# A change to a kernel

A Trainium2 kernel in Tile. Each change is traced through the code before it is run; then its result is given, and at the end why.

## The inputs

From the reference program:

~~~python
D_MODEL = 2048
BATCH = 1
SEQ = 256
DEPTH = 2
LRU_WIDTH = D_MODEL // 2
LRU_HEADS = 4
LRU_BLOCK = LRU_WIDTH // LRU_HEADS
CONV_WIDTH = 4
LRU_C = 8.0
HGRN_WIDTH = D_MODEL // 2
HGRN_EXPAND = 128
HGRN_HEADS = HGRN_WIDTH // HGRN_EXPAND
HGRN_HEAD_V = HGRN_WIDTH // HGRN_HEADS
HGRN_CHUNK = 64
ATTN_HEADS = 16
HEAD_DIM = D_MODEL // ATTN_HEADS
ROPE_DIM = HEAD_DIM // 4
ROPE_THETA = 500000.0
DILATED_GROUPS = ((128, 1), (512, 4), (2048, 16))
DSWA_BLOCK = 128
D_FF = 4 * D_MODEL
NORM_EPS = 1e-6
N_EVEN = (DEPTH + 1) // 2
N_ODD = DEPTH // 2
IN_SPLITS = (LRU_WIDTH, 2 * LRU_WIDTH, 2 * LRU_WIDTH + HGRN_WIDTH,
             2 * LRU_WIDTH + 2 * HGRN_WIDTH, 2 * LRU_WIDTH + 3 * HGRN_WIDTH)
IN_COLS = 2 * LRU_WIDTH + 4 * HGRN_WIDTH
kernel_name = 'hybrid_rglru_hgrn2_dilated_swa'
F32 = jnp.float32
~~~

The reference program's inputs, by name, type and shape:

~~~text
x: float32 [1, 256, 2048]
positions: int32 [1, 256]
norm_mix: float32 [2, 2048]
norm_mlp: float32 [2, 2048]
final_norm: float32 [2048]
rec_w_in: float32 [1, 2048, 6144]
rec_conv_w: float32 [1, 4, 1024]
rec_conv_b: float32 [1, 1024]
lru_w_a: float32 [1, 4, 256, 256]
lru_b_a: float32 [1, 1024]
lru_w_i: float32 [1, 4, 256, 256]
lru_b_i: float32 [1, 1024]
lru_lambda: float32 [1, 1024]
hgrn_lb_logits: float32 [3, 1024]
hgrn_g_norm: float32 [1, 1024]
rec_w_out: float32 [1, 2048, 2048]
attn_w_qkv: float32 [1, 2048, 6144]
attn_w_o: float32 [1, 2048, 2048]
mlp_w1: float32 [2, 2048, 8192]
mlp_w2: float32 [2, 8192, 2048]
~~~

## The kernel

This version passes the check below. Parts that the changes do not touch are left out, as marked.

~~~python
import math
from contextlib import ExitStack
import numpy as np
import concourse.bass as bass
import concourse.tile as tile
from concourse import mybir
from concourse._compat import with_exitstack
F32 = mybir.dt.float32
F32R = mybir.dt.float32r
BF16 = mybir.dt.bfloat16
I32 = mybir.dt.int32
I8 = mybir.dt.int8
AF = mybir.ActivationFunctionType
OP = mybir.AluOpType
AX = mybir.AxisListType
PSUM = bass.MemoryType.PSUM
P = 128
S = 256
D = 2048
KB = D // P
EPS = 1e-6
LEVELS = (1, 2, 4, 8, 16, 32, 64)
NLEV = len(LEVELS)
COLS = {}
# ... lines 25 to 30 left out
NCOL = _at
TC_ID, TC_LNC, TC_FREQ = 0, 128, 512
NTAB = 528
@with_exitstack
def trunk_kernel(ctx, tc, head, x, xtok, xback, cols, tab, masks, pos, fin, w_in, w_gate, w_out, w_qkv, w_o, w1, w2, out):
    nc = tc.nc
    pool = lambda name, bufs=1, **kw: ctx.enter_context(tc.tile_pool(name=name, bufs=bufs, **kw))
    nc.alloc_sbuf_tensor("arena", [P, RING * 2048], F32, side="right")
    base = nc.sbuf_top
    place = lambda name, dtype, n: nc.alloc_sbuf_tensor_at(f"{name}{n}", [P, 2048], dtype, offset=base + n * 8192)[:, :]
    ring = [(place("raw", F32, n), place("low", F32R, n)) for n in range(RING)]
    cst = pool("cst")
    act = pool("act")
    whi = pool("whi", 3)
    tmp = pool("tmp", 2)
    mixers = ExitStack()
    pmm = pool("pmm", 3, space=PSUM)
    psc = pool("psc", 1, space=PSUM)
    stream = lambda: tc.high_priority(offset=PRIO)
    urgent = lambda: tc.high_priority(offset=URGENT)
    class InOrder:
        on = False
        def __init__(self, engine):
            self.engine, self.last = engine, []
        def __getattr__(self, name):
            call = getattr(self.engine, name)
            def issue(*args, **kw):
                i = call(*args, **kw)
                if InOrder.on:
                    self.last = [after(i, self.last)]
                return i
            setattr(self, name, issue)
            return issue
    V, A, T = InOrder(nc.vector), InOrder(nc.scalar), nc.tensor
    xall = act.tile([P, KB * S], F32, name="xall")
    xres = xall.rearrange("p (j d) -> p j d", j=2)
    bufa = act.tile([P, KB, 2 * S], F32R, name="bufa")
    class Chunks:
        def __init__(self):
            self.tiles = [act.tile([P, 4, 2 * S], F32R, name=f"bufb{n}") for n in range(4)]
        def __getitem__(self, at):
            k = at[1]
            if isinstance(k, slice):
                n = k.start // 4
                k = slice(k.start - 4 * n, k.stop - 4 * n)
            else:
                n, k = divmod(k, 4)
            return self.tiles[n][(at[0], k) + tuple(at[2:])]
    bufb = Chunks()
    openers = ExitStack()
    opening = openers.enter_context(tc.tile_pool(name="opening", bufs=1))
    head_in = opening.tile([P, 8 * (S + 512) + P], F32, name="both_in")
# ... lines 83 to 85 left out
    x_in = opening.tile([P, 8, S], F32, name="x_in")
    units = []
    made = {}
    loads, casts = [], []
    def plan(src, n):
        units.extend((src, i) for i in range(n))
    wider = lambda src, i: src is w1 and i % 16 == 8 and i != 8
    order_of = lambda src, i: ORDERS[3 if wider(src, i) else 0 if src is w1 and i not in (0, 64) or src is w_o and not i
                                     else 2 if src is w2 and i == 120 else 1]
    def plan2(src, i):
        for what, u in order_of(src, i):
            units.append((src, None if u is None else i + u, what, i))
    for g, step in enumerate(ORDER.split()):
        if step[0] == "G":
            units.append((w_gate, int(step[1])))
        else:
            units.extend((w_in, 4 * PLACE[step] + i) for i in range(4))
    units.extend((w_out, 4 * n + g) for n in range(2) for g in (2, 3, 0, 1))
    plan2(w_out, 8)
# ... lines 105 to 114 left out
    at = [0, 0, 4]
    users = [-1] * RING
    def slot(user):
        assert users[0] < at[1]
        users[:] = users[1:] + [user]
        ring.append(ring.pop(0))
        return ring[-1]
    seeds = []
    class Weights:
        def __init__(self, raw, step=2048, lo=None):
            self.raw = raw and raw[0]
            self.hi = whi.tile([P, 2048], F32R, name="hi")
            self.lo = (lo or raw)[1]
            for at in range(0, 2048, step) if step else ():
                self.split(at, step)
        def split(self, at, n, w=None):
            h, l = self.part(at, n)
            if w is None:
                w = self.raw[:, at:at + n]
            elif len(w.shape) > 2:
                h, l = (t.rearrange("p (k c) -> p k c", c=512) for t in (h, l))
            casts[:] = [after(A.copy(h, w), seeds + casts)]
            def low():
                i = V.tensor_tensor(l, w, h.bitcast(F32), OP.subtract)
                self.ins = getattr(i, "ins", i)
            if InOrder.on and ticks:
                lows.append(low)
            else:
                low()
        def part(self, at, n):
            return self.hi[:, at:at + n], self.lo[:, at:at + n]
    def fetch():
        u = at[0]
        if u >= len(units):
            return
        at[0] += 1
        src, i = units[u][:2]
        while at[2] <= u:
            reserve()
        with stream():
            held.update(have.pop(u))
            if len(units[u]) > 2:
                combine(u, *units[u])
                return
            made[u] = Weights(held["w"], 2048 if src is w_in else 1024)
    held, have, queue = {}, {}, []
    def needed(u):
        what, then = ((units[v][2:3] or (None,))[0] if v < len(units) else None for v in (u, u + 1))
        return {"t1": 2, "e2": 2, "e3": 0}.get(what, 1) + (then == "t2")
    def reserve():
        u = at[2]
        if u >= len(units):
            return
        at[2] += 1
        got = have[u] = {}
        src, i, what, i0 = (units[u] + (None, None))[:4]
        def load(name, j, home=None, user=u):
            got[name] = slot(user) if home is None else (home.tile([P, 2048], F32, name="bufb2" if home is act else name),)
            queue[:] = [after(nc.sync.dma_start(got[name][0], src[j]), queue)]
            return queue
        with stream():
            if what is None:
                loads[:] = load("w", i)
            elif what == "t1":
                load("t1", i, both)
                load("a", i0, None, next(v for v in range(u, len(units)) if units[v][2] == "a"))
            elif what == "e2":
                load(what, i, None, next(v for v in range(u, len(units)) if units[v][2] == "e3"))
            elif what in ("n", "d"):
                load(what, i)
            elif what == "e1":
                load("e1", i, act)
            if what is not None and what[0] in "te" and what != "e3":
                got["lo"] = slot(u)
            if u + 1 < len(units) and units[u + 1][2:3] == ("t2",):
                load("c", i0 + 5, None, u + 2)
    turned_h = []
    first_sum = []
    def combine(u, src, i, what, i0):
        def add(to, x, y):
            return V.tensor_tensor(held[to][0], held[x][0], held[y][0], OP.add)
        if what == "t1":
            held["s"] = (both.tile([P, 2048], F32, name="s"),)
            i = add("s", "a", "t1")
            first_sum[:] = [after(i, [])]
            if src is w_qkv and i0 == 8:
                after(i, [made[u - 1].ins.name])
        def make(step=2048):
            if what[0] == "e":
                make_more(u, src, what, i0)
                return
            made[u] = Weights(held[{"t1": "s", "t2": "s", "t3": "t1", "t4": "s"}.get(what, what)], step,
                              held["lo"] if what[0] == "t" else None)
        if what == "n" and src is w2 and i0 % 16 == 0 and i == i0 + 6:
            make()
            for name in turned_h:
                tc.add_manual_dep(made[u].ins, name, NOSYNC, reason="order on one engine")
            return
        ahead = units[u + 1][2:3] if u + 1 < len(units) else ()
        if ahead == ("t2",):
            nc.gpsimd.dma_start(held["t1"][0], src[i0 + 5], accum_op=OP.add)
            if (src is w2 and (i0 == LATE_SUM or i0 % 16 == 0)) or (src is w1 and i0 == 64):
                make()
                after(add("s", "s", "c"), [made[u].ins.name])
                return
            add("s", "s", "c")
        make()
        if what == "c":
            nc.gpsimd.dma_start(held["s"][0], src[i0 + 1], accum_op=OP.add)
    def make_more(u, src, what, i0):
        made[u] = Weights(None, 0, held["e2" if what == "e3" else "lo"])
        more, = held["e1"]
        sums_, other = more[:, :1024], more[:, 1024:]
        if what == "e1":
            made[u].split(0, 1024, sums_)
            V.tensor_tensor(sums_, sums_, other, OP.add)
            made[u].split(1024, 1024, sums_)
            nc.gpsimd.dma_start(other, src[i0 + 6][:, :1024], accum_op=OP.add)
        elif what == "e2":
            raw = held["e2"][0]
            V.tensor_tensor(sums_, sums_, raw[:, :1024], OP.add)
            made[u].split(1024, 1024, raw[:, :1024])
            made[u].split(0, 1024, sums_)
            nc.gpsimd.dma_start(sums_, src[i0 + 6][:, 1024:], accum_op=OP.add)
        elif what == "e3":
            made[u].split(0, 1024, other)
            made[u].split(1024, 1024, held["e2"][0][:, 1024:])
        else:
            made[u].split(0, 1024, sums_)
    def fetch_first():
        for u in range(4):
            at[0] += 1
            if u < 2:
                made[u] = Weights(None, 0, slot(u))
                m = u + 1
                for k in range(4 * u, 4 * u + 4, m):
                    piece = slice(at_head(k), at_head(k + m) if k else S + 512 + KB)
                    nc.sync.dma_start(head_in[:, piece], head[:, piece])
                    for i in range(k, k + m):
                        args = (bufa[:, i], block_in(i)[:, :S], gains0[:, i:i + 1])
                        if i:
                            split_to(*args)
                        else:
                            V.tensor_scalar(bufa[:, 0, :S], block_in(0)[:, :S], gains0[:, :1], None, op0=OP.mult)
                        made[u].split((i - 4 * u) * 512, 512, block_in(i)[:, None, S:])
                        if not i:
                            low_to(*args)
                continue
            src, i = units[u]
            made[u] = Weights(slot(u), 0)
            r = made[u].raw
            nc.sync.dma_start(x_in[:, 4 * u - 8:4 * u - 4], x[:, 4 * u - 8:4 * u - 4])
            n = 1024 if u == 2 else 2048
            for m in range(0, 2048, n):
                nc.sync.dma_start(r[:, m:m + n], src[i][:, m:m + n])
            step = 1 if u == 2 else 2
            for m in range(0, 4, step):
                for k in range(4 * u + m, 4 * u + m + step):
                    args = (bufa[:, k], x_in[:, k - 8], gains0[:, k:k + 1])
                    after(high_to(*args), casts if u == 3 else ())
                    low_to(*args)
                made[u].split(512 * m, 512 * step)
    ticks, lanes, lows = [], {}, []
    def settle():
        with stream():
            while lows:
                lows.pop(0)()
    def unit(src, i):
        settle()
        u = at[1]
        assert units[u][0] is src and units[u][1] in (None, i), (u, i)
        at[1] += 1
        if u + 2 >= at[0]:
            fetch()
        while (src is not w_in and at[2] < len(units) and at[2] <= u + (3 if units[at[2]][0] is w_out else 5)
               and users[needed(at[2]) - 1] < u):
            reserve()
        return made.pop(u)
    chain = []
    def mm(*args, **kw):
        chain[:] = [after(T.matmul(*args, **kw), chain)]
    def turn(out_, in_):
        chain[:] = [after(T.transpose(out_, in_, ident), chain)]
    later, turns, steps = [], [], []
    def flush(due=None):
        todo = later[:due]
        del later[:due]
        for f in todo:
            f()
    def turn_some(age=2):
        for t in turns:
            t[0] += 1
        for _ in range(2):
            if turns and turns[0][0] >= age:
                turns.pop(0)[1]()
    def after(ins, names):
        ins = getattr(ins, "ins", ins)
        for n in names:
            tc.add_manual_dep(ins, n, NOSYNC, reason="order on one engine")
        return ins.name
    tables = {AF.Exp: 0, AF.Tanh: 0, AF.Sigmoid: 1, AF.Sqrt: 2, AF.Sin: 3, AF.Abs_reciprocal_sqrt: 4}
    luts = {"kind": None, "now": [], "before": []}
    spare = cst.tile([P, 1], F32, name="spare")
    def lut(out_, in_, func, **kw):
        i = A.activation(out_, in_, func, **kw)
        if luts["kind"] != tables[func]:
            luts.update(kind=tables[func], before=luts["now"], now=[])
        luts["now"].append(after(i, luts["now"][:1] or luts["before"]))
        return i
    def direct(p, w, jobs):
        for blk, mov, first, last in jobs:
            h, l = w.part(blk * P, P)
            mm(p, h, mov[:, :S], start=first, stop=False)
            mm(p, h, mov[:, S:], start=False, stop=False)
            mm(p, l, mov[:, :S], start=False, stop=last)
    def split_to(dst, src, gain=None):
        if gain is None:
            h, l = dst[..., :S], dst[..., S:]
            A.copy(h, src)
            V.tensor_tensor(l, src, h.bitcast(F32), OP.subtract)
        else:
            high_to(dst, src, gain)
            low_to(dst, src, gain)
    def high_to(dst, src, gain):
        return A.activation(dst[:, :S], src, AF.Copy, scale=gain)
    def low_to(dst, src, gain):
        V.scalar_tensor_tensor(dst[:, S:], src, gain, dst[:, :S].bitcast(F32), op0=OP.mult, op1=OP.subtract)
    c_ = cst.tile([P, NCOL + 34], F32, name="c_")[:, :NCOL]
    col = lambda n, i=0, w=1: c_[:, COLS[n][0] + i:COLS[n][0] + i + w]
    ones = tmp.tile([P, ONES], F32, name="nr", bufs=1)[:, :P]
    V.memset(ones, 1.0)
    lut(spare, ones[:, :1], AF.Exp)
    warm = psc.tile([P, P], F32, name="po", bufs=1)
    for _ in range(WARM):
        T.matmul(warm, ones, ones, start=True, stop=True)
    with tc.high_priority():
        fetch_first()
        nc.sync.dma_start(c_, cols)
    opened = [made[3].ins.name]
    tab_ = cst.tile([P, NTAB], F32, name="tab_")
    msk = cst.tile([P, NLEV + 2, P], I8, name="msk")
    ident = tab_[:, TC_ID:TC_ID + P]
    lnc = tab_[:, TC_LNC:TC_LNC + 384]
    epsc = cst.tile([P, 1], F32, name="epsc")
    V.memset(epsc, EPS)
    class Norm:
        def __init__(self, next=True):
            self.next = next
            self.ss = tmp.tile([P, 2, 4], F32, name="ss", bufs=2)
        def add(self, j, n, at=0, m=512, to=None):
            q = tmp.tile([P, S], F32, name="z").bitcast(BF16)
            A.activation(q[:, :m], xres[:, j, n * 512 + at:n * 512 + at + m], AF.Square,
                         accum_out=self.ss[:, j, n:n + 1] if to is None else to)
        def mean(self):
            m = tmp.tile([P, 2], F32, name="nm2", bufs=2)
            V.tensor_reduce(m, self.ss, AX.X, OP.add)
            V.tensor_scalar(m, m, 1.0 / D, EPS, op0=OP.mult, op1=OP.add)
            return m
        def inv_mean(self):
            m = self.mean()
            V.reciprocal(m, m)
            return m
    def rstd(nrm):
        r = tmp.tile([P, 2], F32, name="nr2", bufs=2)
        rsqrt(r, nrm.mean(), 2)
        return r
    def rsqrt(r, v, n):
        t = tmp.tile([P, n], F32, name=f"rs{n}", bufs=2)
        V.tensor_scalar(t.bitcast(I32), v.bitcast(I32), 1, None, op0=OP.logical_shift_right)
        V.tensor_scalar(r.bitcast(I32), t.bitcast(I32), -1.0, float(0x5F3759DF), op0=OP.mult, op1=OP.add)
        for _ in range(3):
            V.tensor_tensor(t, r, r, OP.mult)
            V.scalar_tensor_tensor(t, t, -0.5, v, op0=OP.mult, op1=OP.mult)
            V.scalar_tensor_tensor(r, t, 1.5, r, op0=OP.add, op1=OP.mult)
    def tokens(src, i0, mov, kgs=(0, 1, 2, 3), by_k=False, behind=(), then=()):
        ps = [pmm.tile([P, 512], F32, name="p") for _ in range(2)]
        for g in kgs:
            w = unit(src, i0 + g)
            opens, ends = g == kgs[0], g == kgs[-1]
            hi, lo = ([t[:, i * 512:i * 512 + 512] for i in range(4)] for t in (w.hi, w.lo))
            xs = lambda i, j, at=0: mov[:, 4 * g + i, at + j * P:at + j * P + P]
            if by_k:
                for i in range(4):
                    if ends and i == 1:
                        chain.extend(behind)
                    if src is w_in and not ends:
                        parts = [(j, *p) for p in ((0, hi[i]), (S, hi[i]), (0, lo[i])) for j in range(2)]
                    else:
                        parts = [(j, *p) for j in range(2) for p in ((0, hi[i]), (0, lo[i]), (S, hi[i]))]
                        if opens and not i:
                            parts.insert(1, parts.pop(3))
                    for n, (j, at_, w_) in enumerate(parts):
                        mm(ps[j], xs(i, j, at_), w_, start=opens and not i and at_ == 0 and w_ is hi[0],
                           stop=ends and i == 3 and not any(p[0] == j for p in parts[n + 1:]))
                    if i % 2 and ticks:
                        tick(ticks.pop(0))
            else:
                for j in range(2):
                    if ends and not j:
                        chain.extend(behind)
                    parts = [(i, *p) for i in range(4) for p in ((0, hi[i]), (S, hi[i]))]
                    parts += [(i, 0, lo[i]) for i in range(4)]
                    for n, (i, at_, w_) in enumerate(parts):
                        mm(ps[j], xs(i, j, at_), w_, start=opens and not n, stop=ends and n == 11)
                    if ticks:
                        tick(ticks.pop(0))
# ... lines 421 to 426 left out
    def tick(which):
        for name in which.strip("."):
            if name not in "ab":
                settle()
            with urgent():
                while lanes[name] and next(lanes[name][0], True):
                    lanes[name].pop(0)
        settle()
    def tokens_group(step, rt=None, by_k=False, behind=()):
        ticks[:] = TICKS.get(step, "").split()
        ps = tokens(w_in, 4 * PLACE[step], bufa, by_k=by_k)
        v = vgs.tile([P, 2, 512], F32, name="tk", bufs=7)
        with urgent():
            for j in range(2):
                after(A.activation(v[:, j], ps[j], AF.Copy, scale=1.0 if rt is None else rt[:, j:j + 1]), behind)
        return v
    openers.close()
    vgs = mixers.enter_context(tc.tile_pool(name="vgs", bufs=1))
    wk = mixers.enter_context(tc.tile_pool(name="wk", bufs=2))
    fetch()
    halfs = [after(nc.sync.dma_start(xres[:, 0], xtok[:, 0]), loads)]
    m = tmp.tile([P, 2], F32, name="nm2", bufs=2)
    squares = act.tile([P, 8, S], F32, name="bufb3")
    def square(j):
        q = squares[:, 4 * j:4 * j + 4].rearrange("p m s -> p (m s)").bitcast(BF16)
        return after(A.activation(q, xres[:, j], AF.Square, accum_out=m[:, j:j + 1]), casts[-1:] if j else [])
# ... lines 453 to 459 left out
    rt = tmp.tile([P, 2], F32, name="nr2", bufs=2)
# ... lines 461 to 463 left out
    sp = cst.tile([P, 8], F32, name="sp")
    lam = col("lam", 0, 8)
    e1 = cst.tile([P, 8], F32, name="e1")
    e2 = cst.tile([P, 8], F32, name="e2")
    e3 = cst.tile([P, 8], F32, name="e3")
    after(V.scalar_tensor_tensor(e1, lam, -1.0, lam, op0=OP.mult, op1=OP.min), opened)
    lut(e1, e1, AF.Exp)
    V.tensor_scalar(e2, e1, 2.0, None, op0=OP.add)
# ... lines 472 to 480 left out
    V.scalar_tensor_tensor(sp, e3, 2.0, sp, op0=OP.mult, op1=OP.add)
    sp8 = cst.tile([P, 8], F32, name="sp8")
    V.tensor_scalar(sp8, sp, -8.0, None, op0=OP.mult)
    sp4 = cst.tile([P, 8], F32, name="sp4")
    V.tensor_scalar(sp4, sp, -4.0, None, op0=OP.mult)
    lb = cst.tile([P, 8], F32, name="lb")
    omlb = cst.tile([P, 8], F32, name="omlb")
    ex = cst.tile([P, 24], F32, name="ex")
# ... lines 489 to 500 left out
    def rotary():
        room = wk.tile([P, 128], F32, name="room", bufs=1)
# ... lines 503 to 505 left out
        cosT, sinT = (cst.tile([P, 2, 32], F32, name=name) for name in ("cosT", "sinT"))
# ... lines 507 to 510 left out
        MAGIC = 12582912.0
        V.tensor_scalar(cos, ang, 1.0 / (2.0 * math.pi), None, op0=OP.mult)
        V.tensor_scalar(cos, cos, MAGIC, None, op0=OP.add)
        V.tensor_scalar(cos, cos, MAGIC, None, op0=OP.subtract)
# ... lines 515 to 519 left out
        PI = float(np.nextafter(np.float32(math.pi), np.float32(0)))
# ... lines 521 to 533 left out
    def turned(name, tiles, at, back=False):
        p = psc.tile([P, 2, S], F32, name=name, bufs=2 if name == "pl" else 1)
        for i, (z, m) in enumerate(zip(tiles, at)):
            for j in range(2):
                to = p[:, i, j * P:j * P + P]
                turn(to[:, ::-1] if back and j else to, z[:, j, m * P:m * P + P])
        return p
    def hgrn(c2):
        g, at = c2 // 2, 2 * (c2 % 2)
        bank = "pt" if at else "pd"
        heads = (2 * c2, 2 * c2 + 1)
        slot = 2048 * (c2 % 2)
# ... lines 546 to 563 left out
        kc = wk.tile([P, 2, P], F32, name="kc", bufs=2)
        def gather(c):
            pairs_ = lambda t: t.rearrange("p h (n two c) -> p h n two c", two=2, c=c)
            for j in range(2):
                A.copy(pairs_(kc)[:, :, :, j], pairs_(keys[j])[:, :, :, j])
        yield
        st = wk.tile([P, 2, 3, P], F32, name="st", bufs=2)
        own = st[:, :, :2]
        V.tensor_tensor(own, queries, view(qk, 2 * S, (S, 2), (P - 2 * S, 2), (1, P)), OP.mult)
        high, low = (bufb.tiles[2][:, at + part].rearrange("p (h j s) -> p h j s", h=2, j=2) for part in range(2))
# ... lines 574 to 578 left out
        near = wk.tile([P, 2, 2, P], F32R, name="near", bufs=2)
# ... lines 580 to 584 left out
        while True:
            yield
            if c == 1:
                pd = psc.tile([P, 2, 2, P], F32, name=bank, bufs=1)
            pl = psc.tile([P, 2, P], F32, name="pl", bufs=2)
# ... lines 590 to 621 left out
        po = psc.tile([P, 2, 2, P], F32, name=bank, bufs=1)
# ... lines 623 to 627 left out
        if not at:
            roots[g] = wk.tile([P, 8], F32, name="hs", bufs=2)
        o = wk.tile([P, 2, 2, P], F32, name="ho", bufs=4)
# ... lines 631 to 637 left out
    def finish(g, half):
        if not half:
            hs = roots[g]
            V.tensor_scalar(hs, hs, 1.0 / P, EPS, op0=OP.mult, op1=OP.add)
            roots[g] = wk.tile([P, 8], F32, name="hr", bufs=2)
# ... lines 643 to 645 left out
        for at in pair_:
            o, z = outs[4 * g + at], done[f"g{g}"][:, :, at * P:at * P + P]
            s = tmp.tile([P, S], F32, name="z").rearrange("p (j c) -> p j c", j=2)
# ... lines 649 to 655 left out
        if g and not half:
            bufb.tiles[3] = act.tile([P, 4, 2 * S], F32R, name="bufb3")
        for step in (high_to, low_to):
# ... lines 659 to 661 left out
    xc = wk.tile([P, 8, S], F32, name="xc", bufs=1)
    ones_r = wk.tile([P, P], F32R, name="ones_r", bufs=1)
    A.activation(ones_r, ident, AF.Identity, scale=0.0, bias=1.0)
    def lru_in(n, half):
        b0 = 4 * n + 2 * half
        p = turned("po", [done[f"x{n}"]] * 2, (2 * half, 2 * half + 1), back=True)
        for i in range(2):
            b = b0 + i
            A.activation(xc[:, b], p[:, i], AF.Identity, bias=col("conv_b", b), scale=col("conv_w", 24 + b))
            for t in range(3):
                V.scalar_tensor_tensor(xc[:, b, 3 - t:], p[:, i, :S - 3 + t], col("conv_w", 8 * t + b),
                                       xc[:, b, 3 - t:], op0=OP.mult, op1=OP.add)
            yield
        split_to(bufb[:, b0:b0 + 2], xc[:, b0:b0 + 2])
        yield
    def lru_gates(gp):
        w = unit(w_gate, gp)
        room = rooms[gp] = act.tile([P, 8, S], F32, name="bufb3")
        for m in range(4):
            b = 4 * gp + m
            p = psc.tile([P, 512], F32, name="pl", bufs=2) if m % 2 else pmm.tile([P, 512], F32, name="p")
            for gate in range(2):
                direct(p[:, gate * S:gate * S + S], w,
                       [(gate * 8 + 2 * m + k, bufb[:, (b // 2) * 2 + k], k == 0, k == 1) for k in range(2)])
            with urgent():
                for gate, bname in enumerate(("b_a", "b_i")):
                    lut(room[:, 4 * gate + m], p[:, gate * S:gate * S + S], AF.Sigmoid, bias=col(bname, b))
# ... lines 689 to 709 left out
    def lru_gelu(n):
        y = done[f"y{n}"]
        q = outs[f"y{n}"] = vgs.tile([P, 2, 512], F32, name="tk", bufs=7)
        for j in range(2):
            A.activation(q[:, j], y[:, j], AF.Square, scale=math.sqrt(0.044715))
            V.scalar_tensor_tensor(q[:, j], q[:, j], 1.0, y[:, j], op0=OP.add, op1=OP.mult)
            lut(q[:, j], q[:, j], AF.Sigmoid, scale=2.0 * math.sqrt(2.0 / math.pi))
            V.tensor_tensor(y[:, j], y[:, j], q[:, j], OP.mult)
            yield
    def lru_out(n, half):
        b0 = 4 * n + 2 * half
        p = turned("pt" if half else "pd", [done[f"y{n}"]] * 2, (2 * half, 2 * half + 1), back=True)
        z = outs[f"y{n}"][:, half].rearrange("p (i s) -> p i s", i=2)
        V.tensor_tensor(z, p, xc[:, b0:b0 + 2], OP.mult)
        split_to(bufb[:, b0:b0 + 2], z)
        yield
    def reload():
        for j in range(2):
            nc.sync.dma_start(xres[:, j], xtok[:, j])
# ... lines 729 to 734 left out
    for step in ORDER.split()[1:]:
# ... lines 736 to 741 left out
    both = formx = pair = formh = None
    pairs = ExitStack()
    def open_pairs(layer):
        pool_ = pairs.enter_context(tc.tile_pool(name=f"pair{layer}", bufs=1))
        return pool_, pool_.tile([P, 4, 2, 512], F32R, name="formh")
    def close_mixers():
        nonlocal both, formx, pair, formh
        mixers.close()
        both = ctx.enter_context(tc.tile_pool(name="both", bufs=1))
        formx = both.tile([P, 4, 2, 512], F32R, name="formx")
        pair, formh = open_pairs(0)
# ... lines 753 to 755 left out
    def split_part(dst, at, src):
        h, l = dst[:, at:at + P], dst[:, S + at:S + at + P]
        A.copy(h, src)
        V.tensor_tensor(l, src, h.bitcast(F32), OP.subtract)
    def part_forms(f, k, m, at, src):
        hi, lo = (f[:, k:k + m, h].rearrange("p m (f c) -> p m f c", f=4)[:, :, at] for h in range(2))
        A.copy(hi, src)
        V.tensor_tensor(lo, src, hi.bitcast(F32), OP.subtract)
    def combos(s1, s2, s3, s4, a11, a21, a12, a22):
        V.tensor_tensor(s1, a21, a22, OP.subtract)
        V.tensor_tensor(s3, a11, a21, OP.subtract)
        V.tensor_tensor(s2, s1, a11, OP.subtract)
        V.tensor_tensor(s4, a12, s2, OP.add)
    def add_res(ps, n, nrm, scale=None):
        at = slice(n * 512, n * 512 + 512)
        with urgent():
            for j in range(2):
                V.scalar_tensor_tensor(xres[:, j, at], ps[j], 1.0 if scale is None else scale[:, j:j + 1],
                                       xres[:, j, at], op0=OP.mult, op1=OP.add)
                if nrm:
                    nrm.add(j, n)
    def to_features(n, gname, forms=None):
        def work(half):
            k = 4 * n + 2 * half
            with urgent():
                p = psc.tile([P, 2, S], F32, name="pl", bufs=2)
# ... lines 782 to 788 left out
                z = pair.tile([P, 2, 2, P], F32, name="y4" if half else "y21")
# ... lines 790 to 800 left out
    def mixed_forms(m):
        z = pair.tile([P, 2, 2, P], F32, name="y1", bufs=2)
        b = bufb[:, 2 * m:2 * m + 2].bitcast(F32)
        V.tensor_tensor(z.rearrange("p i j c -> p i (j c)"), b[..., :S], b[..., S:], OP.add)
        a11, a21, a12, a22 = (z[:, i, j] for i in range(2) for j in range(2))
        combos(a22, a11, a21, a12, a11, a21, a12, a22)
        part_forms(formh, m, 1, slice(0, 4), z.rearrange("p i j (one c) -> p one (i j) c", one=1))
    def more_forms(m):
        z = pair.tile([P, 2, 2, P], F32, name="y1", bufs=2)
        b = bufa[:, 8 + 2 * m:10 + 2 * m].bitcast(F32)
        V.tensor_tensor(z.rearrange("p i j c -> p i (j c)"), b[..., :S], b[..., S:], OP.add)
        a11, a21, a12, a22 = (z[:, i, j] for i in range(2) for j in range(2))
        combos(a22, a11, a21, a12, a11, a21, a12, a22)
        src = z.rearrange("p i j c -> p (i j) c")
        homes = [(bufb.tiles[n][:, 0:4:2], src[:, 2 * n:2 * n + 2]) for n in range(2)] if m else [(bufa[:, 0:8:2], src)]
        for home, v in homes:
            A.copy(home[..., P:S], v)
        for home, v in homes:
            V.tensor_tensor(home[..., S + P:], v, home[..., P:S].bitcast(F32), OP.subtract)
    def out_project(src, gname, kgs=None):
        nrm = Norm()
        if src is w_out:
            for n in range(2):
                then = (((), (), (0,), (1,)), ((2,), (3,), (), ()))[n]
                add_res(tokens(src, 4 * n, bufb, kgs, then=then), n, nrm)
                to_features(n, gname, formx)
            second(0, 2, nrm, 1.0, -1.0, lambda n: to_features(n, gname, None), None, src)
        else:
            for n0 in (0, 2):
                second(0, n0, nrm, 1.0, -1.0, lambda n, n0=n0: to_features(n, gname, None if n0 else formh), None, src)
        return nrm
    def blocks(src, i0, n0, mov, forms, events, final):
# ... lines 833 to 841 left out
        alpha, delta, gamma = (pmm.tile([P, 512], F32, name="p") for _ in range(3))
        beta = psc.tile([P, 512], F32, name=("pd" if i0 % 16 else "pt") if src is w_qkv else "po" if n0 else "pt" if src is w_o else "pd", bufs=1)
        bank = {"a": beta, "t1": alpha, "t2": beta, "c": alpha, "t3": beta, "d": gamma, "t4": beta}
        sums = {(0, 0): gamma, (0, 1): beta, (1, 0): alpha, (1, 1): delta}
        opened = []
        def more(f, i):
            home = bufb if i else bufa
            return [home[:, 2 * f, at:at + P] for at in (P, S + P)]
        extra = {"e1": ((alpha, 1024, lambda i: more(3, i)), (beta, 0, lambda i: plain(0, 8 + 2 * i))),
                 "e2": ((alpha, 1024, lambda i: more(2, i)), (beta, 0, lambda i: more(0, i))),
                 "e3": ((beta, 0, lambda i: more(1, i)), (gamma, 1024, lambda i: plain(0, 9 + 2 * i))),
                 "e4": ((beta, 0, lambda i: plain(1, 9 + 2 * i)),)}
        def times(bank, w, get, at=0, m=512, out_=None, terms=4):
            out_ = bank if out_ is None else out_
            parts = [(i, k, 0) for i in range(terms) for k in range(2)] + [(i, 0, 1) for i in range(terms)]
            for n, (i, k, low) in enumerate(parts):
                mm(out_, get(i)[k], w.part(i * 512 + at, m)[low], start=not any(b is bank for b in opened),
                   stop=n == 3 * terms - 1, skip_group_check=True)
                opened.append(bank)
        def seed(to, bank):
            with urgent():
                seeds[:] = [after(A.copy(to, bank), [])]
            opened.append(to)
# ... lines 865 to 868 left out
        def finish_sums(m):
            for at in ((n, j) for n in range(2) for j in range(2)):
                if ends[at] == m:
                    final(*at, sums[at])
        for m, (what, u) in enumerate(order):
# ... lines 874 to 878 left out
            elif what == "t4" and src is w2 and i0 + 4 * n0 == 120:
                times(beta, w, side[what], 0, S, beta[:, :S])
                final(0, 1, beta)
                rest = psc.tile([P, 512], F32, name="pt", bufs=1)
# ... lines 883 to 907 left out
    def to_h(n, tiles):
        def work():
            ps = []
            turned_h.clear()
            for y in tiles:
                ps.append(psc.tile([P, 4, P], F32, name="pl", bufs=2))
# ... lines 914 to 933 left out
    def first(i0, n0):
        keep, tiles = {}, {}
        def u2(bank):
            with urgent():
                keep["y2"] = pair.tile([P, 512], F32, name="y2")
                A.copy(keep["y2"], bank)
        def relu2(n, j, y, src):
            A.activation(y, src, AF.Relu)
            A.activation(y, y, AF.Square)
            tiles[n, j] = y
            if (n, 1 - j) in tiles:
                to_h(n0 + n, (tiles[n, 0], tiles[n, 1]))
        def u3(bank):
            with urgent():
                y = keep["y4"]
                V.tensor_tensor(y, y, bank, OP.subtract)
                relu2(1, 1, y, y)
        def final(n, j, bank):
            with urgent():
                if (n, j) == (1, 1):
                    keep["y4"] = pair.tile([P, 512], F32, name="y4")
                    A.copy(keep["y4"], bank)
                elif not n:
                    y = pair.tile([P, 512], F32, name="y21" if j else "y1", bufs=1 if j else 2)
                    relu2(0, j, y, bank)
                else:
                    y = keep["y2"]
                    V.tensor_tensor(y, bank, y, OP.subtract)
                    relu2(n, j, y, y)
        blocks(w1, i0, n0, bufa, formx, {"t2": u2, "t3": u3}, final)
        if n0:
            bufb.tiles[2] = act.tile([P, 4, 2 * S], F32R, name="bufb2")
    def second(i0, n0, nrm, r2, r2n, done, gains, src=w2):
        def to_x(bank, j, n, r, last):
            at = slice(n * 512, n * 512 + 512)
            with urgent():
                r = r if isinstance(r, float) else r[:, j:j + 1]
                V.scalar_tensor_tensor(xres[:, j, at], bank, r, xres[:, j, at], op0=OP.mult, op1=OP.add)
                if nrm and last:
                    nrm.add(j, n, 0, S if ending and (j, n) == (1, LAST) else 512)
        ending = nrm and not nrm.next
        ends = {}
        def rest(bank):
            x_ = xres[:, 1, LAST * 512 + S:LAST * 512 + 512]
            with urgent():
                V.scalar_tensor_tensor(x_, bank, r2[:, 1:2], x_, op0=OP.mult, op1=OP.add)
                q = tmp.tile([P, S], F32, name="z")
                V.scalar_tensor_tensor(q, x_, 1.0, x_, op0=OP.mult, op1=OP.mult, accum_out=nrm.rest)
        if ending and n0:
            nrm.rest = tmp.tile([P, 2], F32, name="r2n", bufs=2)[:, :1]
            ends["rest"] = rest
        def u2(bank):
            to_x(bank, 0, n0 + 1, r2n, False)
            if gains:
                gains()
        def u3(bank):
            to_x(bank, 1, n0 + 1, r2n, True)
            done(n0 + 1)
# ... lines 992 to 995 left out
    def mlp(layer, nrm, nxt, gname):
        fing = []
        def gains():
            for n, name in enumerate(("y1", "y1", "y2", "y4")):
                fing.append(pair.tile([P, 512], F32, name=name, bufs=2 if n < 2 else 1))
                nc.gpsimd.dma_start(fing[n], bass.AP(tensor=fin.tensor, offset=fin.offset + 512 * n,
                                                     ap=[[0, P], [1, 512]]))
        r2 = nrm.inv_mean()
        r2n = tmp.tile([P, 2], F32, name="r2n", bufs=2)
# ... lines 1005 to 1008 left out
        for q in range(4):
            ends = nxt if q == 3 else None
            def done(n):
# ... lines 1012 to 1015 left out
                elif n != LAST:
                    def gain(n=n, at=slice(n * 512, n * 512 + 512)):
                        for j in range(2):
                            V.tensor_tensor(xres[:, j, at], xres[:, j, at], fing[n], OP.mult)
# ... lines 1020 to 1033 left out
    vgs = mixers.enter_context(tc.tile_pool(name="vgs1", bufs=1))
    wk = mixers.enter_context(tc.tile_pool(name="wk2", bufs=2))
    def rope(t):
        t = t.rearrange("p j (h d) -> p j h d", d=P)
        a = tmp.tile([P, S], F32, name="z").rearrange("p (j h d) -> p j h d", j=2, h=4)
        cos, sin = (angles[name][:, :, None, :] for name in ("cos", "sin"))
        for half in range(2):
            at, other = (slice(16 * h, 16 * h + 16) for h in (half, 1 - half))
            V.tensor_tensor(a[..., at], t[..., other], sin[..., at].to_broadcast([P, 2, 4, 16]), OP.mult)
        t = t[..., :32]
        V.tensor_tensor(t, t, cos.to_broadcast([P, 2, 4, 32]), OP.mult)
        V.tensor_tensor(t, t, a, OP.add)
    def other_forms():
        part_forms(formx, 0, 4, slice(1, 3), sums.rearrange("p m (f c) -> p m f c", f=4)[:, :, 1:3])
    def columns(i0, name, bufs, turned=False, behind=lambda: None):
        v = vgs.tile([P, 2, 2, 512], F32, name=name, bufs=bufs)
        early = i0 == 0
        def hold(n, j, bank, scale=True):
            with urgent():
                if scale:
                    A.activation(v[:, j, n], bank, AF.Copy, scale=rt[:, j:j + 1])
                else:
                    A.copy(v[:, j, n], bank)
        def add(j, bank, r, op):
            with urgent():
                if early:
                    args = (v[:, j, 1], bank) if j else (bank, v[:, j, 1])
                    i = V.tensor_tensor(v[:, j, 1], *args, OP.subtract)
                    A.activation(v[:, j, 1], v[:, j, 1], AF.Copy, scale=rt[:, j:j + 1])
                else:
                    i = V.scalar_tensor_tensor(v[:, j, 1], bank, r[:, j:j + 1], v[:, j, 1], op0=OP.mult, op1=op)
                lastv[:] = [after(i, [])]
        def final(n, j, bank):
            if (n, j) == (1, 0):
                add(0, bank, rt, OP.subtract)
            else:
                hold(n, j, bank, not (early and n))
# ... lines 1071 to 1078 left out
    def attend(hd, z):
        qk = room[:, hd % 3]
        q, k = qk[:, :S], qk[:, S:]
        at = slice((hd % 4) * P, (hd % 4) * P + P)
        def turned():
            with urgent():
                p = psc.tile([P, 512], F32, name="pl", bufs=2)
                for n in range(2):
                    for j in range(2):
                        turn(p[:, n * S + j * P:n * S + j * P + P], z[:, j, n, at])
                A.copy(qk, p)
        def scores():
            with urgent():
                ps_ = psc.tile([P, 384], F32, name="pl", bufs=2)
                mm(ps_[:, :P], q[:, :P], k[:, :P], start=True, stop=True)
                mm(ps_[:, P:], q[:, P:], k, start=True, stop=True)
                s = wk.tile([P, 384], F32, name="as", bufs=2)
                V.scalar_tensor_tensor(s, ps_, P ** -0.5, lnc, op0=OP.mult, op1=OP.add)
                nm = wk.tile([P, 2], F32, name="nm", bufs=2)
                ll = wk.tile([P, 2], F32, name="ll", bufs=2)
# ... lines 1099 to 1106 left out
        def weights():
            s = made_s.pop(hd)
            with urgent():
                pt = psc.tile([P, 384], F32, name="pl", bufs=2)
# ... lines 1111 to 1114 left out
                else:
                    if hd % 4 == 0:
                        held_t[hd // 4] = vgs.tile([P, 4, 512], F32, name="qk", bufs=2)
# ... lines 1118 to 1120 left out
        def mixed(name="po", bufs=1):
            vg, st = vgroups[hd // 8], made_t.pop(hd)
            if hd == 8:
                bufb.tiles[2] = act.tile([P, 4, 2 * S], F32R, name="bufb2")
            if hd == 12:
                bufb.tiles[3] = act.tile([P, 4, 2 * S], F32R, name="bufb3")
            vs = slice((hd % 8) * P, (hd % 8) * P + P)
            with urgent():
                po = psc.tile([P, S], F32, name=name, bufs=bufs)
# ... lines 1130 to 1145 left out
    room = act.tile([P, 4, 512], F32, name="bufb3")
    sums = act.tile([P, 4, 2 * S], F32, name="bufb2")
    with urgent():
        rt = rstd(nx1)
        rtn = tmp.tile([P, 2], F32, name="r2n", bufs=2)
# ... lines 1151 to 1166 left out
    def handover():
        nonlocal pair, formh
        mixers.close()
        pair, formh = open_pairs(1)
# ... lines 1171 to 1179 left out
    with urgent():
        for j in range(2):
            m = tmp.tile([P, 1], F32, name="fm", bufs=2)
            r = tmp.tile([P, 1], F32, name="fr", bufs=2)
            t = tmp.tile([P, 1], F32, name="ft", bufs=2)
# ... lines 1185 to 1193 left out
            h = tmp.tile([P, 2], F32, name="nr2", bufs=2)[:, :1]
# ... lines 1195 to 1199 left out
        for j in range(2):
            def scale(e, n, at=0, w=512, gain=False):
                x_ = xres[:, j, n * 512 + at:n * 512 + at + w]
                if gain:
                    V.scalar_tensor_tensor(x_, x_, rr[j], fing[n][:, at:at + w], op0=OP.mult, op1=OP.mult)
                elif e is A:
                    A.activation(x_, x_, AF.Copy, scale=rr[j])
                else:
                    V.tensor_scalar(x_, x_, rr[j], None, op0=OP.mult)
            def store(e, first, last):
                at = slice(first, last)
                e.dma_start(out[:, j, at], xres[:, j, at])
# ... lines 1212 to 1229 left out
LAST = 2
LATE_SUM = 56
PRIO = 150
RING = 6
URGENT = 400
ORDER = "v0 x0 x1 q0 G0 f0 q1 f1 G1 v1 g0 y0 g1 y1"
TICKS = {
# ... lines 1237 to 1248 left out
PLACE = {step: n for n, step in enumerate(step for step in ORDER.split() if step[0] != "G")}
WARM = 10
ONES = 240
PLACES = ((2, 3, 5, 6), (2, 5, 8, 9), (3, 7, 10, 11), (4, 9, 12, 13))
LAST_HEAD = (4, 8, 11, 13)
LINE = 64
SCRATCH = 4096
_A = (("t1", 4), ("a", 0))
_B = (("t2", 5), ("c", None))
_C = (("t3", None), ("d", 1), ("n", 2), ("t4", None), ("n", 3))
_E = (("e1", 2),) + _A + (("n", 7), ("e2", 6)) + _B + (("e3", None), ("t3", None), ("d", 1), ("e4", None), ("n", 3), ("t4", None))
ORDERS = (_A + (("n", 6),) + _B + (("n", 7),) + _C, _A + (("n", 7),) + _B + (("n", 6),) + _C,
          _A + (("n", 7),) + _B + (("n", 6), ("t3", None), ("d", 1), ("n", 2), ("n", 3), ("t4", None)),
          _E)
NOSYNC = mybir.DependencyInfo(mybir.DependencyClass.NoSync, mybir.DependencyReason.DATA)
# ... lines 1264 to 1285 left out
PAIRED = (0, 2, 4, 6, 1, 3, 5, 7) + tuple(range(8, KB))
# ... lines 1287 to 1289 left out
    def toks(w, order=range(KB)):
        b = n(w).reshape(KB, P, -1)[list(order)].reshape(4, 4, P, w.shape[1] // 512, 512)
        return b.transpose(3, 0, 2, 1, 4).reshape(-1, P, 2048)
# ... lines 1293 to 1298 left out
    w_in = [toks(wi[:, at:at + 512]) for at in ("xyqfvg".index(step[0]) * 1024 + int(step[1]) * 512 for step in PLACE)]
    def gate(w):
        return n(w).reshape(2, 2, 2, P, 2, P).transpose(0, 3, 1, 4, 2, 5).reshape(2, P, 8, P)
# ... lines 1302 to 1308 left out
    def by_rows(t):
        t = t.reshape(16, P, 4, 512).copy()
        both = np.stack([t[10], t[14]], axis=1)
        t[10], t[14] = (both[:, ::1 - 2 * k, k::2].reshape(P, 4, 512) for k in range(2))
        return t.reshape(16, P, 2048)
# ... lines 1314 to 1335 left out
def kernel(**inputs):
# ... lines 1337 to 1341 left out
    for name, a in _layout(inputs).items():
        arrays[f"in_{name}"] = a
        args.append(nc.dram_tensor(f"in_{name}", a.shape, mybir.dt.from_np(a.dtype), kind="ExternalInput").ap())
    args.append(nc.dram_tensor("out_0", (P, 2, D), F32, kind="ExternalOutput").ap())
# ... lines 1346 to 1351 left out
~~~

## The check

Each version is built for the chip and then run in the instruction-level simulator with its race detector on. The run must end, and the outputs must be finite and agree with the reference within bounds. A version can fail by a data race, a semaphore race, a deadlock, NaN or inf, wrong values, a read of memory that it has not written, or a refusal by the build. The simulator fills memory that was never written with NaN and refuses most reads of bytes that still belong to an earlier tile. Tile gives a tile its slot at its first write; tiles of one tag take their slots in the order in which the code first writes them, while other ready work may be reordered; a deadlock over slots is found when the kernel is built. The race detector takes semaphore waits and drains, with what follows from them, as order. Queue order serves between TensorE's matmuls and transposes, except in the row-tile case below; on another engine it does not order a compute instruction's write after an earlier compute instruction's read, whatever the distance. It also counts as data races, when nothing orders them, two engines on one PSUM bank and 32-partition quadrant, reads included; two matmuls from different row tiles of one tiling mode into one bank and quadrant; and two Pool instructions in which different Q7 cores both read or both write the same 16 partitions, the cores being counted from each operand's start partition. A wait on an engine's compute instruction covers its earlier compute instructions. Most reads of SBUF or PSUM bytes last written under another tensor's name are refused, padding included.

## Change 1, to the kernel above

~~~diff
--- before.py
+++ after.py
@@ -37,8 +37,17 @@
     pool = lambda name, bufs=1, **kw: ctx.enter_context(tc.tile_pool(name=name, bufs=bufs, **kw))
     nc.alloc_sbuf_tensor("arena", [P, RING * 2048], F32, side="right")
     base = nc.sbuf_top
-    place = lambda name, dtype, n: nc.alloc_sbuf_tensor_at(f"{name}{n}", [P, 2048], dtype, offset=base + n * 8192)[:, :]
-    ring = [(place("raw", F32, n), place("low", F32R, n)) for n in range(RING)]
+    class Slot:
+        def __init__(self, n):
+            def place(name, dtype, at=0, m=2048):
+                return nc.alloc_sbuf_tensor_at(f"{name}{n}", [P, m], dtype, offset=base + n * 8192 + 4 * at)[:, :]
+            self.raw, self.low = place("raw", F32), place("low", F32R)
+            self.raws, self.lows = ([place(f"{name}{h}_", dtype, 1024 * h, 1024) for h in range(2)]
+                                    for name, dtype in (("raw", F32), ("low", F32R)))
+    def cut(whole, halves, at, n):
+        h = at // 1024
+        return whole[:, at:at + n] if n > 1024 else halves[h][:, at - 1024 * h:at - 1024 * h + n]
+    ring = [Slot(n) for n in range(RING)]
     cst = pool("cst")
     act = pool("act")
     whi = pool("whi", 3)
@@ -122,15 +131,15 @@
     seeds = []
     class Weights:
         def __init__(self, raw, step=2048, lo=None):
-            self.raw = raw and raw[0]
+            self.raw, self.halved = raw, step != 2048
             self.hi = whi.tile([P, 2048], F32R, name="hi")
-            self.lo = (lo or raw)[1]
+            self.lo = lo or raw
             for at in range(0, 2048, step) if step else ():
                 self.split(at, step)
         def split(self, at, n, w=None):
             h, l = self.part(at, n)
             if w is None:
-                w = self.raw[:, at:at + n]
+                w = cut(self.raw.raw, self.raw.raws, at, n)
             elif len(w.shape) > 2:
                 h, l = (t.rearrange("p (k c) -> p k c", c=512) for t in (h, l))
             casts[:] = [after(A.copy(h, w), seeds + casts)]
@@ -142,7 +151,9 @@
             else:
                 low()
         def part(self, at, n):
-            return self.hi[:, at:at + n], self.lo[:, at:at + n]
+            if self.halved:
+                return self.hi[:, at:at + n], cut(self.lo.low, self.lo.lows, at, n)
+            return self.hi[:, at:at + n], self.lo.low[:, at:at + n]
     def fetch():
         u = at[0]
         if u >= len(units):
@@ -169,8 +180,12 @@
         got = have[u] = {}
         src, i, what, i0 = (units[u] + (None, None))[:4]
         def load(name, j, home=None, user=u):
-            got[name] = slot(user) if home is None else (home.tile([P, 2048], F32, name="bufb2" if home is act else name),)
-            queue[:] = [after(nc.sync.dma_start(got[name][0], src[j]), queue)]
+            got[name] = slot(user) if home is None else home.tile([P, 2048], F32, name="bufb2" if home is act else name)
+            parts = [(got[name], slice(None))] if home else [(got[name].raw, slice(None))]
+            if name == "e2" or name == "w" and src is not w_in:
+                parts = [(got[name].raws[h], slice(1024 * h, 1024 * h + 1024)) for h in range(2)]
+            for to, cols_ in parts:
+                queue[:] = [after(nc.sync.dma_start(to, src[j][:, cols_]), queue)]
             return queue
         with stream():
             if what is None:
@@ -192,9 +207,9 @@
     first_sum = []
     def combine(u, src, i, what, i0):
         def add(to, x, y):
-            return V.tensor_tensor(held[to][0], held[x][0], held[y][0], OP.add)
+            return V.tensor_tensor(*(held[n] if n in ("s", "t1") else held[n].raw for n in (to, x, y)), OP.add)
         if what == "t1":
-            held["s"] = (both.tile([P, 2048], F32, name="s"),)
+            held["s"] = both.tile([P, 2048], F32, name="s")
             i = add("s", "a", "t1")
             first_sum[:] = [after(i, [])]
             if src is w_qkv and i0 == 8:
@@ -203,8 +218,12 @@
             if what[0] == "e":
                 make_more(u, src, what, i0)
                 return
-            made[u] = Weights(held[{"t1": "s", "t2": "s", "t3": "t1", "t4": "s"}.get(what, what)], step,
-                              held["lo"] if what[0] == "t" else None)
+            if what[0] == "t":
+                made[u] = Weights(None, 0, held["lo"])
+                made[u].halved = False
+                made[u].split(0, 2048, held["t1" if what == "t3" else "s"])
+            else:
+                made[u] = Weights(held[what], step)
         if what == "n" and src is w2 and i0 % 16 == 0 and i == i0 + 6:
             make()
             for name in turned_h:
@@ -212,7 +231,7 @@
             return
         ahead = units[u + 1][2:3] if u + 1 < len(units) else ()
         if ahead == ("t2",):
-            nc.gpsimd.dma_start(held["t1"][0], src[i0 + 5], accum_op=OP.add)
+            nc.gpsimd.dma_start(held["t1"], src[i0 + 5], accum_op=OP.add)
             if (src is w2 and (i0 == LATE_SUM or i0 % 16 == 0)) or (src is w1 and i0 == 64):
                 make()
                 after(add("s", "s", "c"), [made[u].ins.name])
@@ -220,10 +239,10 @@
             add("s", "s", "c")
         make()
         if what == "c":
-            nc.gpsimd.dma_start(held["s"][0], src[i0 + 1], accum_op=OP.add)
+            nc.gpsimd.dma_start(held["s"], src[i0 + 1], accum_op=OP.add)
     def make_more(u, src, what, i0):
         made[u] = Weights(None, 0, held["e2" if what == "e3" else "lo"])
-        more, = held["e1"]
+        more = held["e1"]
         sums_, other = more[:, :1024], more[:, 1024:]
         if what == "e1":
             made[u].split(0, 1024, sums_)
@@ -231,14 +250,14 @@
             made[u].split(1024, 1024, sums_)
             nc.gpsimd.dma_start(other, src[i0 + 6][:, :1024], accum_op=OP.add)
         elif what == "e2":
-            raw = held["e2"][0]
-            V.tensor_tensor(sums_, sums_, raw[:, :1024], OP.add)
-            made[u].split(1024, 1024, raw[:, :1024])
+            raw = held["e2"].raws[0]
+            V.tensor_tensor(sums_, sums_, raw, OP.add)
+            made[u].split(1024, 1024, raw)
             made[u].split(0, 1024, sums_)
             nc.gpsimd.dma_start(sums_, src[i0 + 6][:, 1024:], accum_op=OP.add)
         elif what == "e3":
             made[u].split(0, 1024, other)
-            made[u].split(1024, 1024, held["e2"][0][:, 1024:])
+            made[u].split(1024, 1024, held["e2"].raws[1])
         else:
             made[u].split(0, 1024, sums_)
     def fetch_first():
@@ -261,12 +280,14 @@
                             low_to(*args)
                 continue
             src, i = units[u]
-            made[u] = Weights(slot(u), 0)
-            r = made[u].raw
+            raw = slot(u)
+            made[u] = Weights(raw, 0, slot(u) if u == 2 else None)
+            r = raw.raw
             nc.sync.dma_start(x_in[:, 4 * u - 8:4 * u - 4], x[:, 4 * u - 8:4 * u - 4])
             n = 1024 if u == 2 else 2048
-            for m in range(0, 2048, n):
-                nc.sync.dma_start(r[:, m:m + n], src[i][:, m:m + n])
+            for m in range(0, 2048, 1024):
+                n = 1024
+                queue[:] = [after(nc.sync.dma_start(cut(r, raw.raws, m, n), src[i][:, m:m + n]), [])]
             step = 1 if u == 2 else 2
             for m in range(0, 4, step):
                 for k in range(4 * u + m, 4 * u + m + step):
@@ -391,7 +412,7 @@
         for g in kgs:
             w = unit(src, i0 + g)
             opens, ends = g == kgs[0], g == kgs[-1]
-            hi, lo = ([t[:, i * 512:i * 512 + 512] for i in range(4)] for t in (w.hi, w.lo))
+            hi, lo = zip(*(w.part(i * 512, 512) for i in range(4)))
             xs = lambda i, j, at=0: mov[:, 4 * g + i, at + j * P:at + j * P + P]
             if by_k:
                 for i in range(4):
~~~

### Trace

**Step 1. The hunks in order.**
- Hunk 1: each ring entry becomes a `Slot` with six tensors over the same 8192 bytes: `raw{n}`, `low{n}` (2048 columns) and the halves `raw0_{n}`, `raw1_{n}`, `low0_{n}`, `low1_{n}` (1024 columns, offset `4 * at`). `cut` picks whole or half.
- Hunks 2 and 3: `Weights` holds slots; `halved = step != 2048`; `split` reads raw through `cut`; `part` returns the low part through `cut` when halved.
- Hunk 4: `load` issues two half DMAs for `e2` and for `w` when `src is not w_in`.
- Hunks 5 to 7: `combine` drops the tuples; `t` units get `halved = False` and one split of 2048.
- Hunks 8 and 9: `make_more` reads `held["e2"].raws[0]` and `raws[1]`.
- Hunk 10: `fetch_first` takes a second slot for unit 2, loads units 2 and 3 by halves and sets `queue`.
- Hunk 11: `tokens` takes `hi`, `lo` from `w.part`.

**Step 2. Placement.** Half 1 of slot n starts at `base + n * 8192 + 4096` and ends at `base + (n + 1) * 8192`. Slot 5 ends at 49152 bytes, the arena's `RING * 2048` floats. Names such as `raw0_3` and `raw3` are distinct. `cut(…, 1536, 512)` gives h = 1, columns 512:1024 of the half, in range. No space is added.

**Step 3. Is every read under the name of the last write?**
- Units 0, 1: `Weights(None, 0, slot(u))` is halved; `split((i - 4 * u) * 512, 512, …)` writes `lows[0]` or `lows[1]`; `w.part(i * 512, 512)` reads the same.
- Unit 2: DMAs write `raws[0]`, `raws[1]`; splits of 512 read them and write `lows` of another slot.
- Unit 3: `split(0, 1024)`, `split(1024, 1024)` read `raws[h]`, write `lows[h]`.
- Later `w_in`: whole `raw` in, step 2048, whole `low` out; `part` takes `self.lo.low`.
- `w_gate`, plain `w_out`: half loads, step 1024, `lows`; `direct` reads `part(blk * P, P)` through `cut`.
- `t` units: `split(0, 2048, …)` writes `low`, read as `low`.
- `a`, `c`, `n`, `d`: `raw` loaded whole, split whole.
- `e2`, `e3`: `raws[0]` read in `e2`; `e3` writes `lows[0]` over it and reads `raws[1]` before writing `lows[1]`.

Each reader meets the name its writer used. In the half loads the `src[j][:, cols_]` source has 1024 columns, like the destination.

**Step 4. The ring walked by hand.** `slot` runs `assert users[0] < at[1]`, shifts `users`, and rotates. The unit list begins v0 (0 to 3), x0 (4 to 7), x1 (8 to 11), all `w_in`. In `fetch_first`, `at[1]` is 0:
- u = 0 takes slot 0, u = 1 slot 1, u = 2 slots 2 (raw) and 3 (lo), u = 3 slot 4.
- `users` becomes [-1, 0, 1, 2, 2, 3]; each assert saw -1 < 0.

The `fetch()` after `openers.close()` has u = 4, `at[2]` = 4: `reserve` takes slot 5, `users[0]` = -1, `users` = [0, 1, 2, 2, 3, 4].

Then `unit` is called (first from lines left out, 453 to 463 and 729 to 741; any fetch there is unseen):
- `unit(0)`: `at[1]` = 1, 2 >= 5 false.
- `unit(1)`, `unit(2)`: 3 >= 5, 4 >= 5 false.
- `unit(3)`: `at[1]` = 4, fetch 5, `users[0]` = 0 < 4; slot 0.
- `unit(4)`: fetch 6, slot 1, 1 < 5. `unit(5)`: fetch 7, slot 2, 2 < 6. `unit(6)`: fetch 8, slot 3, 2 < 7.

The asserts hold. In program order unit 0's matmuls are traced before the load into slot 0.

**Step 5. What changes at slot reuse?** Before the change all six slots went to units 0 to 5 one each, and slot 0 was reused as `raw0` written after `low0` was read: identical ranges, two names. Now unit 5, a `w_in` unit, runs `nc.sync.dma_start(to, src[j][:, cols_])` with `to = got[name].raw`, the whole `raw0`, 8192 bytes. The previous accesses to those bytes are the matmul reads of `low0_0` (bytes 0 to 4095) and `low1_0` (bytes 4096 to 8191), in `mm(ps[j], xs(i, j, at_), w_, …)` with `lo[i]`.

Does anything else order this DMA after those matmuls? `after(…, queue)` adds only `NOSYNC` edges to earlier DMAs. `whi` has 3 slots: unit 5's `hi` waits for unit 2's release, but that holds `A.copy(h, w)`, which comes after the DMA, not the DMA itself. The Trainium skill, "DMA: Bandwidth & Descriptors", states that DMA engines wait on no semaphore; only a wait on the issuing sequencer orders them. So the order rests wholly on the dependency tracking between `raw0` and `low0_0`, `low1_0`.

**Step 6. Does the tracking cover partly overlapping tensors?** The passing code needs the order `low{n}` read, then `raw{n}` written, with no manual edge, so tensors placed at one address are related somehow: by byte range, or by equal placement. The printed lines do not show which. If by byte range, halves are covered in both directions and gain finer waits. If by equal offset and shape, whole against half is unordered, first at slot 0 for unit 5. The arena tensor underlies all of these but is never accessed. The change's purpose, letting a half be split once its own DMA lands, presupposes whole-tensor granularity with overlap tracking between placed tensors. The question stays open on the builder's side; no printed line removes an order.

**Step 7. In-place splits.** For unit 3, `V.tensor_tensor(l, w, h.bitcast(F32), OP.subtract)` has `w` in `raw0_4` and `l` in `low0_4`, exactly the same bytes, element for element. The prior reader `A.copy(h, w)` is ordered because the subtract reads `h`. Half 1 is disjoint from half 0, so the second copy reads untouched `raw1_4`. For unit 2, the new second slot keeps the four 512-column lows out of the raw bytes. In `e3`, `lows[0]` overwrites `raws[0]`, last read by `A.copy` and two VectorE ops in `e2`: equal range, two names, the relation of step 6's passing case.

**Step 8. Types and remaining lines.** `add("s", "a", "t1")` gives tile, `held["a"].raw`, tile; `add("s", "s", "c")` gives tile, tile, `.raw`. `raw = slot(u)` is evaluated before the second `slot(u)`. `self.lo = lo or raw` and `if home` test plain objects. `made[u].ins` is set by `low()` in the `t` split as before. The `t` split passes a 2-D `w`, so no rearrange. `queue` now starts with unit 3's last DMA; unit 4's load gains a `NOSYNC` edge to an earlier DMA on the same queue, which forms no cycle. `needed` counts slots, which are unchanged for reserved units. `blocks` is partly left out; its printed `times` uses `w.part(i * 512 + at, m)`, within one half for m ≤ 512. A use of `w.lo` or `.raw` in the omitted lines cannot be checked.

**Step 9. Weighing.** Names, ranges, ring asserts and values close on printed lines. The riskiest new access is unit 5's whole-slot DMA into `raw0` over `low0_0` and `low1_0`; it closes only if placed tensors are related by overlapping bytes, with `assert users[0] < at[1]` keeping the write after the reads in program order. A data race there is possible, not shown; a refusal from an omitted line is less likely. The forecast is a pass, with the data race as the main alternative.

Verdict before the run: it passes the check (chance of passing: 62 in 100).

### Result

The version passed the check.

## Why change 1 passed

A near version read memory that it had not written, or went out of bounds:

~~~text
RuntimeError: Attempt to read data for sbuf tensor raw0_4_81 (id: 33) accessed memory that's potentially conflicting with
  - raw4_79 (line 43, id: 31)
~~~

From that version to this one:

~~~diff
--- before.py
+++ after.py
@@ -182,5 +182,9 @@
         def load(name, j, home=None, user=u):
             got[name] = slot(user) if home is None else home.tile([P, 2048], F32, name="bufb2" if home is act else name)
-            queue[:] = [after(nc.sync.dma_start(got[name] if home else got[name].raw, src[j]), queue)]
+            parts = [(got[name], slice(None))] if home else [(got[name].raw, slice(None))]
+            if name == "e2" or name == "w" and src is not w_in:
+                parts = [(got[name].raws[h], slice(1024 * h, 1024 * h + 1024)) for h in range(2)]
+            for to, cols_ in parts:
+                queue[:] = [after(nc.sync.dma_start(to, src[j][:, cols_]), queue)]
             return queue
         with stream():
@@ -282,5 +286,6 @@
             nc.sync.dma_start(x_in[:, 4 * u - 8:4 * u - 4], x[:, 4 * u - 8:4 * u - 4])
             n = 1024 if u == 2 else 2048
-            for m in range(0, 2048, n):
+            for m in range(0, 2048, 1024):
+                n = 1024
                 queue[:] = [after(nc.sync.dma_start(cut(r, raw.raws, m, n), src[i][:, m:m + n]), [])]
             step = 1 if u == 2 else 2
~~~

The version holds because every read of a ring slot uses the tensor name under which those bytes were last written. The check states the rule: most such reads under another name are refused.

The tightest place is unit 3 in `fetch_first`. It has `Weights(raw, 0, None)`, and `split(512 * m, 512 * step)` with `step` 2 has n = 1024. So `cut(self.raw.raw, self.raw.raws, at, n)` returns `raws[h]`. The lines `for m in range(0, 2048, 1024):` and `n = 1024` make the DMAs write `raws[h]` too.

In the near version n stayed 2048 for u = 3, so `cut` returned the whole `raw`. Units 0 and 1 take slots 0 and 1, unit 2 takes slots 2 and 3, and unit 3 takes slot 4. The DMA wrote `raw4`, and the first split, likely its `A.copy(h, w)`, read `raw0_4`. These are the two tensors in the message.

The `parts` lines in `load` close the same mismatch for `e2` and for `w` with `src is not w_in`, which are read through `raws`. The run stopped before reaching them. The kernel before the change had one `raw` name per slot for both accesses. Whether the near version would harm a chip run is not run.

The trace in hindsight. Step 3 decided it: each reader matched its writer's name, unit 3's `raws[h]` included.

Step 4's count is right on the printed lines: at `unit(3)`, `u + 2 >= at[0]` is 5 >= 5, and `fetch` takes u = 5 with `at[1]` = 4. It assumes that the left-out lines hold no further fetch, as the step itself says. 

Steps 5, 6 and 9 ranked the whole-over-halves reuse of slot 0 as riskiest and left it on unseen builder behaviour. The pass settles it for the simulator: no race was reported. Step 8's doubt about `w.lo` in left-out lines is also settled.

To carry over. When a change lays whole and half tensors over the same SBUF bytes, follow each load and each split through the function that picks the view, and confirm the size passed by the writer selects the same name as the size passed by the reader.
